# Transformer block: differential attention, convolution mixing and product-key expert layer

A Trainium2 kernel in Tile, and a series of changes to it. Each change is traced through the code, then its result is given.

The kernel normalises 512 tokens plus 16 meta tokens, runs differential attention with a convolution branch, and then a product-key expert layer over 128 by 128 experts. Most matrix products use fp16 high and low halves, with three matmuls for each block of the contraction. Token tile 0 gathers its chosen expert rows by indirect DMA through `g_issue` and `g_use`, while tiles 1 to 3 are computed densely: `finish_topk` builds gate weights into `gscr`, `u_prod` computes the expert activations, and the final loop accumulates into six `po` banks. Tile pools give out slots by tag and semaphores follow each tile's reads and writes. `issue_after` adds ordering edges on one engine so that the side work falls behind chosen instructions.

## The inputs

The reference program's inputs, by name, type and shape:

~~~text
x: float32 [1, 512, 1024]
meta_tokens: float32 [16, 1024]
ln_in_g: float32 [1024]
ln_in_b: float32 [1024]
rel_bias: float32 [32, 4]
w_in: float32 [1, 1024, 3072]
conv_w: float32 [1, 3, 512]
lambda_q1: float32 [1, 64]
lambda_k1: float32 [1, 64]
lambda_q2: float32 [1, 64]
lambda_k2: float32 [1, 64]
subln_g: float32 [1, 128]
w_out: float32 [1, 1024, 1024]
ln1_g: float32 [1, 1024]
ln1_b: float32 [1, 1024]
peer_w_q: float32 [1, 1024, 2048]
peer_sub_keys: float32 [1, 8, 2, 128, 128]
peer_u: float32 [1, 16384, 1024]
peer_v: float32 [1, 16384, 1024]
ln2_g: float32 [1, 1024]
ln2_b: float32 [1, 1024]
~~~

## The kernel

This version passes the check below.

~~~python
import math
from contextlib import ExitStack
import numpy as np
import concourse.bass as bass
import concourse.tile as tile
from concourse import mybir
F32 = mybir.dt.float32
F16 = mybir.dt.float16
I32 = mybir.dt.int32
U32 = mybir.dt.uint32
AF = mybir.ActivationFunctionType
OP = mybir.AluOpType
AX = mybir.AxisListType
P = 128
D = 1024
KT = D // P
NM = 16
T = 512
NT = T // P
L = NM + T
H = 4
DK = 64
PH = 8
NK = 128
K = 16
ALPHA = 2.0 ** 0.25
EPS = 1e-5
NEG = -1e30
LAM0 = 0.8 - 0.6 * math.exp(0.0)
WS = 256.0
GS = 64.0
RW = 655
NB = 32
DT = 3
TD = DT * P
CT = 32
TB = 8
LAG = 4
LATE = 4
GG = 4
NSP = 36
NR = 20
SIDE = 3.1
def _bcast(ap, n):
    return bass.AP(tensor=ap.tensor, offset=ap.offset, ap=[[0, P], [1, n]])
def build(tc, A, out):
    nc = tc.nc
    V, S, G, PE, SY = nc.vector, nc.scalar, nc.gpsimd, nc.tensor, nc.sync
    PSUM, DRAM = bass.MemoryType.PSUM, bass.MemoryType.DRAM
    st = ExitStack()
    per = st.enter_context(tc.tile_pool(name="per", bufs=1))
    small = st.enter_context(tc.tile_pool(name="small", bufs=4))
    dram = st.enter_context(tc.tile_pool(name="dram", bufs=1, space=DRAM))
    psA = st.enter_context(tc.tile_pool(name="psA", bufs=2, space=PSUM))
    ps_ = st.enter_context(ExitStack())
    psB = ps_.enter_context(tc.tile_pool(name="psB", bufs=6, space=PSUM))
    def bank(dt=F32):
        return psB.tile([P, 512 if dt == F32 else 1024], dt, name="b" if dt == F32 else "bh", tag="b")
    def bankA():
        return psA.tile([P, 512], F32, name="pa")
    x1 = [per.tile([P, D], F32, name=f"x1_{i}") for i in range(NT)]
    tTh = per.tile([P, KT, L], F16, name="tTh")
    tTl = per.tile([P, KT, L], F16, name="tTl")
    ident = per.tile([P, P], F16, name="ident")
    mhalf = per.tile([P, 1], F32, name="mhalf")
    V.memset(mhalf, -0.5)
    def rstd(var, n, eps):
        ve = small.tile([P, 1], F32, name="ve")
        y = small.tile([P, 1], F32, name="ry")
        t = small.tile([P, 1], F32, name="rt")
        V.tensor_scalar(ve[:n], var, eps, None, op0=OP.add)
        G.tensor_tensor(y[:n], ve[:n], mhalf[:n], op=OP.pow)
        V.scalar_tensor_tensor(t[:n], y[:n], y[:n], ve[:n], op0=OP.mult, op1=OP.mult)
        V.tensor_scalar(t[:n], t[:n], -0.5, 1.5, op0=OP.mult, op1=OP.add)
        V.tensor_tensor(y[:n], y[:n], t[:n], op=OP.mult)
        return y
    def layer_norm(x, n, g, b, pool_add, act_norm=False, halves=None):
        stt = small.tile([P, 2, 6], F32, name="bst")
        mv = small.tile([P, 2], F32, name="bmv")
        for c in range(2):
            V.bn_stats(stt[:n, c, :], x[:n, c * 512:(c + 1) * 512])
        V.bn_aggr(mv[:n], stt[:n])
        r = rstd(mv[:n, 1:2], n, EPS)
        if halves:
            for c in range(2):
                cs = slice(c * 512, c * 512 + 512)
                y = x[:n, cs]
                V.tensor_scalar(y, y, mv[:n, 0:1], r[:n], op0=OP.subtract, op1=OP.mult)
                V.tensor_tensor(y, y, g[:n, cs], op=OP.mult)
                V.tensor_tensor(y, y, b[:n, cs], op=OP.add)
                halves(cs)
            return
        if act_norm:
            mr = small.tile([P, 1], F32, name="mr")
            V.scalar_tensor_tensor(mr[:n], mv[:n, 0:1], -1.0, r[:n], op0=OP.mult, op1=OP.mult)
            S.activation(x[:n], x[:n], AF.Identity, bias=mr[:n], scale=r[:n])
        else:
            V.tensor_scalar(x[:n], x[:n], mv[:n, 0:1], r[:n], op0=OP.subtract, op1=OP.mult)
        V.tensor_tensor(x[:n], x[:n], g[:n], op=OP.mult)
        (G if pool_add else V).tensor_tensor(x[:n], x[:n], b[:n], op=OP.add)
    def split(hi, lo, src, scale):
        S.activation(hi, src, AF.Copy, scale=scale)
        V.scalar_tensor_tensor(lo, src, scale, hi, op0=OP.mult, op1=OP.subtract)
    def split_pool(hi, lo, src, scale):
        S.activation(src, src, AF.Copy, scale=scale)
        S.activation(hi, src, AF.Copy)
        G.tensor_tensor(lo, src, hi, op=OP.subtract)
    rw = ExitStack()
    wst = rw.enter_context(tc.tile_pool(name="wst", bufs=3, side="right"))
    def split_rows(x, n, pool, lo_eng):
        xh = pool.tile([P, D], F16, name="xh")
        xl = pool.tile([P, D], F16, name="xl")
        S.activation(xh[:n], x[:n], AF.Copy)
        lo_eng.tensor_tensor(xl[:n], x[:n], xh[:n], op=OP.subtract)
        return xh, xl
    def rows_to_T(xs, n, c0, dve=False):
        for s, d in zip(xs, (tTh, tTl)):
            p = bank(F16).rearrange("p (k t) -> p k t", k=KT)
            for k in range(KT):
                PE.transpose(p[:, k, :n], s[:n, k * P:(k + 1) * P], ident[:n, :n])
            (S.copy if d is tTh and not dve else V.tensor_copy)(d[:, :, c0:c0 + n], p[:, :, :n])
    def load_w(src, nb, pool=False):
        wh = wst.tile([P, KT, 512], F16, name="wh")
        wl = wst.tile([P, KT, 512], F16, name="wl")
        for j in range(4):
            w = wst.tile([P, 2, 512], F32, name="w", bufs=4)
            s = slice(j * 2, j * 2 + 2)
            SY.dma_start(w, src[nb, :, s, :])
            (split_pool if pool else split)(wh[:, s, :], wl[:, s, :], w, WS)
        return wh, wl
    def mm3(o, lh, ll, rh, rl, nk, first=True, last=True):
        n = 0
        for k in range(nk):
            for a, b in ((lh, rh), (lh, rl), (ll, rh)):
                m = PE.matmul(o, a(k), b(k), start=first and n == 0, stop=last and n == 3 * nk - 1)
                n += 1
        return m
    def top16(o, oi, x, tmp):
        V.max(o[:, 0:8], x)
        V.max_index(oi[:, 0:8], o[:, 0:8], x)
        V.match_replace(out=tmp, in_to_replace=o[:, 0:8], in_values=x, imm_value=-3.0e38)
        V.max(o[:, 8:16], tmp)
        V.max_index(oi[:, 8:16], o[:, 8:16], tmp)
    with ExitStack() as s1:
        q = s1.enter_context(tc.tile_pool(name="q", bufs=1))
        lnv = [q.tile([P, D], F32, name=f"lnv{j}") for j in range(2)]
        xm = q.tile([NM, D], F32, name="xm", tag="gc")
        SY.dma_start(x1[0], A["x"][0:P, :])
        SY.dma_start(lnv[0], _bcast(A["ln_in_g"], D))
        SY.dma_start(lnv[1], _bcast(A["ln_in_b"], D))
        SY.dma_start(ident, A["ident"])
        SY.dma_start(x1[1], A["x"][P:2 * P, :])
        bias = [q.tile([P, L], F32, name=f"bias{h}") for h in range(H)]
        lam = q.tile([P, 1], F32, name="lam")
        ld = q.tile([P, 2], F32, name="ld")
        sg = q.tile([P, P], F32, name="sg")
        cw = q.tile([P, 4, 3], F32, name="cw")
        wk = s1.enter_context(tc.tile_pool(name="wk", bufs=2))
        lv = wk.tile([P, 4, DK], F32, name="lv", tag="y", bufs=1)
        qh = q.tile([P, H, T], F16, name="qh")
        ql = q.tile([P, H, T], F16, name="ql")
        kh = q.tile([P, H, L], F16, name="kh")
        kl = q.tile([P, H, L], F16, name="kl")
        vh = q.tile([P, NT, T], F16, name="vh")
        vl = q.tile([P, NT, T], F16, name="vl")
        vmh = q.tile([NM, T], F16, name="vmh")
        vml = q.tile([NM, T], F16, name="vml")
        mixh = q.tile([P, KT, T], F16, name="mixh")
        mixl = q.tile([P, KT, T], F16, name="mixl")
        gc = q.tile([P, 4, 2 + T], F32, name="gc", tag="gc")
        def projT(w, c, r0, r1):
            p = bank()
            cs = slice(c * P, (c + 1) * P)
            mm3(p[:, :r1 - r0], lambda k: w[0][:, k, cs], lambda k: w[1][:, k, cs],
                lambda k: tTh[:, k, r0:r1], lambda k: tTl[:, k, r0:r1], KT)
            return p[:, :r1 - r0]
        W = {}
        def tile_v(i):
            n = NM if i < 0 else P
            r0 = 0 if i < 0 else NM + i * P
            x = xm if i < 0 else x1[i]
            if i == 0:
                xh = wk.tile([P, D], F16, name="xh")
                xl = wk.tile([P, D], F16, name="xl")
                def half(cs):
                    S.activation(xh[:, cs], x[:, cs], AF.Copy)
                    V.tensor_tensor(xl[:, cs], x[:, cs], xh[:, cs], op=OP.subtract)
                layer_norm(x, n, *lnv, pool_add=False, halves=half)
                rows_to_T((xh, xl), n, r0)
            else:
                layer_norm(x, n, *lnv, pool_add=i > 1, act_norm=i > 0)
                rows_to_T(split_rows(x, n, wk, G if i > 1 else V), n, r0)
            if "v" not in W:
                W["v"] = load_w(A["w_in"], 2)
                SY.dma_start(xm, A["meta_tokens"])
                for k in range(2, NT):
                    SY.dma_start(x1[k], A["x"][k * P:(k + 1) * P, :])
            wv = W["v"]
            p = bank()
            mm3(p[:n], lambda k: tTh[:, k, r0:r0 + n], lambda k: tTl[:, k, r0:r0 + n],
                lambda k: wv[0][:, k, :], lambda k: wv[1][:, k, :], KT)
            if i < 0:
                split(vmh, vml, p[:n], 1.0 / WS)
            else:
                split(vh[:, i, :], vl[:, i, :], p[:n], 1.0 / WS)
        for i in (0, 1, 2, 3, -1):
            tile_v(i)
        wkk = load_w(A["w_in"], 1)
        oh = wk.tile([NB + 1, RW], F32, name="bkt", tag="lg")
        SY.dma_start(oh, A["bucket"])
        rb = wk.tile([NB + 1, H], F32, name="rb", bufs=1)
        V.memset(rb[NB:NB + 1, :], NEG)
        SY.dma_start(rb[:NB, :], A["rel_bias"])
        row = wk.tile([H, RW], F32, name="row", tag="lg")
        for c0, c1 in ((0, 512), (512, RW)):
            p = bank()
            PE.matmul(p[:H, :c1 - c0], rb, oh[:, c0:c1], start=True, stop=True)
            S.copy(row[:, c0:c1], p[:H, :c1 - c0])
        drow = dram.tile([H, RW], F32, name="drow")
        scr = dram.tile([H, P, RW], F32, name="scr")
        S.dma_start(drow, row)
        dr, sk = drow[:, :], scr[:, :, :]
        G.dma_start(scr, bass.AP(tensor=dr.tensor, offset=dr.offset, ap=[[RW, H], [0, P], [1, RW]]))
        for h in range(H):
            G.dma_start(bias[h], bass.AP(tensor=sk.tensor, offset=sk.offset + h * P * RW + 127,
                                         ap=[[RW - 1, P], [1, L]]))
        for j, n in enumerate(("lambda_q1", "lambda_k1", "lambda_q2", "lambda_k2")):
            SY.dma_start(lv[:, j, :], _bcast(A[n], DK))
        SY.dma_start(sg, _bcast(A["subln_g"], P))
        SY.dma_start(cw, A["conv_w"])
        wq_ = load_w(A["w_in"], 0)
        for h in range(H):
            split(kh[:, h, :NM], kl[:, h, :NM], projT(wkk, h, 0, NM), 1.0 / WS)
            split(kh[:, h, NM:], kl[:, h, NM:], projT(wkk, h, NM, L), 1.0 / WS)
        SY.dma_start(lnv[0], _bcast(A["ln1_g"], D))
        SY.dma_start(lnv[1], _bcast(A["ln1_b"], D))
        for i in range(NT):
            S.activation(x1[i], x1[i], AF.Copy, scale=ALPHA)
        for j in range(2):
            V.scalar_tensor_tensor(lv[:, 2 * j, :], lv[:, 2 * j, :], 1.0, lv[:, 2 * j + 1, :],
                                   op0=OP.mult, op1=OP.mult, accum_out=ld[:, j:j + 1])
        S.activation(ld, ld, AF.Exp)
        V.tensor_tensor(lam, ld[:, 0:1], ld[:, 1:2], op=OP.subtract)
        V.tensor_scalar(lam, lam, LAM0, None, op0=OP.add)
        V.tensor_scalar(sg, sg, 1.0 - LAM0, None, op0=OP.mult)
        for h in range(H):
            split(qh[:, h, :], ql[:, h, :], projT(wq_, h, NM, L), 1.0 / WS)
        def conv_gc(c):
            if c == 0:
                W["gc"] = load_w(A["w_in"], 4, pool=True)
            S.activation(gc[:, c, :2], projT(W["gc"], c, NM - 2, NM), AF.Copy, scale=1.0 / WS)
            S.activation(gc[:, c, 2:], projT(W["gc"], c, NM, L), AF.Copy, scale=1.0 / WS)
        def conv_z(c):
            if c == 0:
                W["z"] = load_w(A["w_in"], 5, pool=True)
            for s, r0, r1 in ((slice(0, 2), NM - 2, NM), (slice(2, 2 + T), NM, L)):
                V.scalar_tensor_tensor(gc[:, c, s], projT(W["z"], c, r0, r1), 1.0 / WS, gc[:, c, s],
                                       op0=OP.mult, op1=OP.mult)
        def conv_gb(c):
            if c == 0:
                W["gb"] = load_w(A["w_in"], 3, pool=True)
            y = wk.tile([P, T], F32, name="y", bufs=1)
            V.tensor_scalar(y, gc[:, c, 2:], cw[:, c, 2:3], None, op0=OP.mult)
            V.scalar_tensor_tensor(y, gc[:, c, 1:1 + T], cw[:, c, 1:2], y, op0=OP.mult, op1=OP.add)
            V.scalar_tensor_tensor(y, gc[:, c, :T], cw[:, c, 0:1], y, op0=OP.mult, op1=OP.add)
            V.scalar_tensor_tensor(y, projT(W["gb"], c, NM, L), 1.0 / WS, y, op0=OP.mult, op1=OP.mult)
            S.activation(mixh[:, 4 + c, :], y, AF.Copy)
            V.tensor_tensor(mixl[:, 4 + c, :], y, mixh[:, 4 + c, :], op=OP.subtract)
        def out_proj(i, nb):
            for b in range(2):
                if ("wo", b) not in W:
                    W["wo", b] = load_w(A["w_out"], b, pool=True)
            p = bank()
            w = W["wo", nb]
            ts = slice(i * P, (i + 1) * P)
            mm3(p, lambda k: mixh[:, k, ts], lambda k: mixl[:, k, ts],
                lambda k: w[0][:, k, :], lambda k: w[1][:, k, :], KT)
            c = slice(nb * 512, nb * 512 + 512)
            V.scalar_tensor_tensor(x1[i][:, c], p, 1.0 / WS, x1[i][:, c], op0=OP.mult, op1=OP.add)
            if nb == 1:
                last = i >= 2
                layer_norm(x1[i], P, *lnv, pool_add=not last, act_norm=not last)
                W["x", i] = split_rows(x1[i], P, wk, V if last else G)
        def out_T(i):
            rows_to_T(W["x", i], P, NM + i * P, dve=i == NT - 1)
            if i:
                S.activation(x1[i], x1[i], AF.Copy, scale=ALPHA)
        pp_, pt_, o_ = {}, {}, {}
        def att_a(i, h):
            c0 = 384 - P * i
            w = NM + P * (i + 1)
            lg = wk.tile([P, 2, L], F32, name="lg")
            qs = slice(i * P, (i + 1) * P)
            for m in range(2):
                r = slice(m * DK, (m + 1) * DK)
                for f0 in range(0, w, 512):
                    f1 = min(w, f0 + 512)
                    p = bankA()
                    mm3(p[:, :f1 - f0], lambda k: qh[r, h, qs], lambda k: ql[r, h, qs],
                        lambda k: kh[r, h, f0:f1], lambda k: kl[r, h, f0:f1], 1)
                    V.scalar_tensor_tensor(lg[:, m, f0:f1], p[:, :f1 - f0], DK ** -0.5,
                                           bias[h][:, c0 + f0:c0 + f1], op0=OP.mult, op1=OP.add)
            nm = small.tile([P, 2], F32, name="nm")
            z = small.tile([P, 2], F32, name="z")
            V.tensor_reduce(nm, lg[:, :, :w], axis=AX.X, op=OP.max, negate=True)
            for m in range(2):
                S.activation(lg[:, m, :w], lg[:, m, :w], AF.Exp, bias=nm[:, m:m + 1],
                             accum_out=z[:, m:m + 1])
            ph = wk.tile([P, 2, L], F16, name="ph", bufs=3)
            pl = wk.tile([P, 2, L], F16, name="pl")
            S.activation(ph[:, :, :w], lg[:, :, :w], AF.Copy)
            G.tensor_tensor(pl[:, :, :w], lg[:, :, :w], ph[:, :, :w], op=OP.subtract)
            pp_[i, h] = ph, pl, z
        def att_t(i, h):
            nb = i + 1
            ph, pl, z = pp_.pop((i, h))
            pT = wk.tile([P, 2, 2, NT, P], F16, name="pT")
            pTm = wk.tile([NM, 2, 2, P], F16, name="pTm")
            tm = bank(F16).rearrange("p (a m t) -> p a m t", a=4, m=2)
            for a, s in enumerate((ph, pl)):
                t = bank(F16).rearrange("p (m b t) -> p m b t", m=2, b=4)
                for m in range(2):
                    PE.transpose(tm[:NM, a, m, :], s[:, m, :NM], ident)
                    for b in range(nb):
                        PE.transpose(t[:, m, b, :], s[:, m, NM + b * P:NM + (b + 1) * P], ident)
                (S.copy if a == 0 else V.tensor_copy)(pT[:, a, :, :nb, :], t[:, :, :nb, :])
            S.copy(pTm, tm[:NM, :2])
            pt_[i, h] = pT, pTm, z
        def att_b(i, h):
            nb = i + 1
            pT, pTm, z = pt_.pop((i, h))
            po = bank()
            hs = slice(h * P, (h + 1) * P)
            for m in range(2):
                o = po[:, m * P:(m + 1) * P]
                mm3(o, lambda k: pTm[:, 0, m, :], lambda k: pTm[:, 1, m, :],
                    lambda k: vmh[:, hs], lambda k: vml[:, hs], 1, last=False)
                mm3(o, lambda k: pT[:, 0, m, k, :], lambda k: pT[:, 1, m, k, :],
                    lambda k: vh[:, k, hs], lambda k: vl[:, k, hs], nb, first=False)
            rz = small.tile([P, 2], F32, name="rz")
            V.reciprocal(rz, z)
            V.tensor_tensor(rz[:, 1:2], rz[:, 1:2], lam, op=OP.mult)
            o0 = wk.tile([P, P], F32, name="o0")
            o1 = wk.tile([P, P], F32, name="o1")
            V.tensor_scalar(o1, po[:, P:2 * P], rz[:, 1:2], None, op0=OP.mult)
            V.scalar_tensor_tensor(o0, po[:, :P], rz[:, 0:1], o1, op0=OP.mult, op1=OP.subtract)
            ss = small.tile([P, 1], F32, name="ss")
            V.scalar_tensor_tensor(o1, o0, 1.0 / P, o0, op0=OP.mult, op1=OP.mult, accum_out=ss)
            r = rstd(ss, P, EPS)
            V.scalar_tensor_tensor(o0, o0, r, sg, op0=OP.mult, op1=OP.mult)
            oh_ = wk.tile([P, 2, P], F16, name="ohl")
            S.activation(oh_[:, 0, :], o0, AF.Copy)
            V.tensor_tensor(oh_[:, 1, :], o0, oh_[:, 0, :], op=OP.subtract)
            o_[i, h] = oh_
        def att_c(i, h):
            oh_ = o_.pop((i, h))
            t = bank(F16)
            for a in range(2):
                PE.transpose(t[:, a * P:(a + 1) * P], oh_[:, a, :], ident)
            S.copy(mixh[:, h, i * P:(i + 1) * P], t[:, :P])
            V.tensor_copy(mixl[:, h, i * P:(i + 1) * P], t[:, P:2 * P])
        units = [(i, h) for i in range(NT) for h in range(H)]
        fill = [(f, (c,)) for f in (conv_gc, conv_z, conv_gb) for c in range(4)]
        fill += [(out_proj, (0, 0)), (out_proj, (0, 1)),
                 (out_proj, (1, 0)), (lambda: (out_proj(1, 1), out_T(0)), ())]
        att_a(*units[0])
        att_a(*units[1])
        for n, u in enumerate(units):
            if n + 2 < len(units):
                att_a(*units[n + 2])
            att_t(*u)
            if fill:
                f, args = fill.pop(0)
                f(*args)
            att_b(*u)
            if n:
                att_c(*units[n - 1])
        for i in range(2, NT):
            for nb in range(2):
                if (i, nb) == (NT - 1, 0):
                    att_c(*units[-1])
                out_proj(i, nb)
            out_T(i - 1)
        wqs = {0: load_w(A["w_q"], 0)}
        pq0 = [bank() for _ in range(4)]
        def pq_mm(w, pq, r0, r1):
            for c in range(4):
                cs = slice(c * P, (c + 1) * P)
                mm3(pq[c][:, r0:r1], lambda k: w[0][:, k, cs], lambda k: w[1][:, k, cs],
                    lambda k: tTh[:, k, NM + r0:NM + r1], lambda k: tTl[:, k, NM + r0:NM + r1], KT)
        pq_mm(wqs[0], pq0, 0, 384)
        out_T(NT - 1)
        pq_mm(wqs[0], pq0, 384, 512)
    per2 = st.enter_context(tc.tile_pool(name="per2", bufs=1))
    iot = per2.tile([P, NK], F16, name="iot", tag="g0")
    SY.dma_start(iot, A["iota"])
    svt = per2.tile([P, NT, PH, 2, K], F32, name="svt", tag="g1")
    sv = [svt[:, i] for i in range(NT)]
    iv = [per2.tile([P, PH, 2, K], U32, name=f"iv{i}") for i in range(NT)]
    gscr = dram.tile([DT, P // CT, P, NK, CT], F32, name="gscr")
    ascr = dram.tile([NK, P, TD], F32, name="ascr")
    i16 = per2.tile([P, K, K], F16, name="i16")
    SY.dma_start(i16, A["iota16"])
    idx = per2.tile([P, P], I32, name="idx")
    gat = per2.tile([P, P], F32, name="gat")
    gact = per2.tile([P, P], F32, name="gact")
    acc = per2.tile([P, D], F32, name="acc")
    up = st.enter_context(tc.tile_pool(name="up", bufs=2))
    actp = st.enter_context(tc.tile_pool(name="actp", bufs=NR))
    lastu = [None]
    apair = [None]
    UHL = {}
    def u_load(n1):
        uf = up.tile([P, KT, NK], F32, name="uf", bufs=5)
        SY.dma_start(uf, A["uT"][n1])
        uh = up.tile([P, KT, NK], F16, name="uh", bufs=3)
        ul = up.tile([P, KT, NK], F16, name="ul", bufs=3)
        split(uh, ul, uf, WS)
        UHL[n1] = uh, ul
    def u_prod(n1):
        if n1 not in UHL:
            u_load(n1)
        uh, ul = UHL.pop(n1)
        p = bankA()
        lastu[0] = mm3(p[:, :TD], lambda k: uh[:, k, :], lambda k: ul[:, k, :],
                       lambda k: tTh[:, k, NM + P:], lambda k: tTl[:, k, NM + P:], KT)
        if n1 % 2 == 0:
            apair[0] = actp.tile([P, 2, TD], F32, name="act", bufs=NR // 2)
        a = apair[0][:, n1 % 2, :]
        S.activation(a, p[:, :TD], AF.Gelu, scale=1.0 / WS)
        return a
    ACT = {}
    def u_first(n1):
        if n1 not in UHL:
            u_load(n1)
        if n1 + 1 < NSP + NR:
            u_load(n1 + 1)
        ACT[n1] = u_prod(n1)
        if n1 < NSP:
            del ACT[n1]
            if n1 % 2:
                G.dma_start(ascr[n1 - 1:n1 + 1].rearrange("n p t -> p n t"), apair[0])
    with ExitStack() as s5:
        kp = s5.enter_context(tc.tile_pool(name="kp", bufs=1, side="right"))
        keyh = kp.tile([P, PH, 2, NK], F16, name="keyh")
        keyl = kp.tile([P, PH, 2, NK], F16, name="keyl")
        for hf in range(4):
            kf = kp.tile([P, 2, 2, NK], F32, name="kf")
            SY.dma_start(kf, A["keysT"][:, 2 * hf:2 * hf + 2])
            split(keyh[:, 2 * hf:2 * hf + 2], keyl[:, 2 * hf:2 * hf + 2], kf, WS)
        for nb in range(4):
            if nb < 3:
                wqs[nb + 1] = load_w(A["w_q"], nb + 1, pool=True)
            w = wqs.pop(nb)
            if nb == 0:
                pq = pq0
            else:
                pq = [bank() for _ in range(4)]
                pq_mm(w, pq, 0, 512)
            todo = []
            for hh in range(2):
                h = nb * 2 + hh
                pqh = kp.tile([P, 2, T], F16, name="pqh", bufs=2)
                pql = kp.tile([P, 2, T], F16, name="pql", bufs=2)
                for j in range(2):
                    split(pqh[:, j, :], pql[:, j, :], pq[2 * hh + j], 1.0 / WS)
                for i in range(NT):
                    ts = slice(i * P, (i + 1) * P)
                    p = bankA()
                    for j in range(2):
                        mm3(p[:, j * NK:(j + 1) * NK], lambda k: pqh[:, j, ts], lambda k: pql[:, j, ts],
                            lambda k: keyh[:, h, j, :], lambda k: keyl[:, h, j, :], 1)
                    sc = kp.tile([P, 2, NK], F32, name="sc", bufs=8)
                    S.activation(sc, p[:, :2 * NK].rearrange("p (j n) -> p j n", j=2), AF.Copy,
                                 scale=1.0 / WS)
                    todo.append((h, i, sc))
            for n, (h, i, sc) in enumerate(todo):
                if nb == 3 and n % 3 == 0:
                    u_first(n // 3)
                s2 = kp.tile([P, 2, NK], F32, name="s2", bufs=2)
                for j in range(2):
                    top16(sv[i][:, h, j], iv[i][:, h, j], sc[:, j], s2[:, j])
    rw.close()
    gw = st.enter_context(tc.tile_pool(name="gw", bufs=5))
    tk = ExitStack()
    tkp = tk.enter_context(tc.tile_pool(name="tkp", bufs=1, side="right"))
    NC_ = 80
    def finish_topk(i):
        cand = tkp.tile([P, PH, NC_], F32, name="cand")
        c2 = tkp.tile([P, PH, NC_], F32, name="c2", tag="soh")
        a_, b_ = sv[i][:, :, 0, :], sv[i][:, :, 1, :]
        V.tensor_tensor(cand[:, :, :16], a_[:, :, 0:1].to_broadcast([P, PH, 16]), b_, op=OP.add)
        V.tensor_tensor(cand[:, :, 16:72].rearrange("p h (a b) -> p h a b", a=7),
                        a_[:, :, 1:8].unsqueeze(3).to_broadcast([P, PH, 7, 8]),
                        b_[:, :, 0:8].unsqueeze(2).to_broadcast([P, PH, 7, 8]), op=OP.add)
        V.tensor_tensor(cand[:, :, 72:], a_[:, :, 8:], b_[:, :, 0:1].to_broadcast([P, PH, 8]), op=OP.add)
        sc = tkp.tile([P, PH, K], F32, name="tsc")
        ci = tkp.tile([P, PH, K], U32, name="tci")
        for h in range(PH):
            top16(sc[:, h], ci[:, h], cand[:, h], c2[:, h])
            if h % 4 == 3:
                yield 3.0
        t = [tkp.tile([P, PH, K], U32, name=f"ti{j}") for j in range(2)]
        fs = tkp.tile([P, 4, PH, K], F32, name="tf", tag="cand")
        f = [fs[:, j] for j in range(4)]
        V.tensor_scalar(t[0], ci, 3, None, op0=OP.logical_shift_right)
        V.tensor_scalar(t[1], ci, 7, None, op0=OP.bitwise_and)
        V.tensor_copy(f[0], t[0])
        V.tensor_copy(f[1], t[1])
        V.scalar_tensor_tensor(f[2], f[0], 9.0, f[1], op0=OP.is_equal, op1=OP.mult)
        V.tensor_tensor(f[1], f[1], f[2], op=OP.subtract)
        V.tensor_scalar(f[3], f[0], 1.0, 8.0, op0=OP.is_equal, op1=OP.mult)
        ab = tkp.tile([P, 2, PH, K], F16, name="ab")
        V.tensor_tensor(ab[:, 1], f[1], f[3], op=OP.add)
        V.tensor_scalar(f[0], f[0], -1.0, 0.0, op0=OP.add, op1=OP.max)
        V.tensor_tensor(ab[:, 0], f[0], f[2], op=OP.add)
        ivh = tkp.tile([P, PH, 2, K], F16, name="ivh")
        V.tensor_copy(ivh, iv[i])
        yield 2.0
        sel = [tkp.tile([P, PH, K], F16, name=f"sel{j}") for j in range(2)]
        for j in range(2):
            o = tkp.tile([P, PH, K, K], F16, name="soh", tag="soh")
            V.tensor_tensor(o, ab[:, j].unsqueeze(2).to_broadcast([P, PH, K, K]),
                            i16.unsqueeze(1).to_broadcast([P, PH, K, K]), op=OP.is_equal)
            (V if i <= 1 else G).tensor_tensor(
                o, o, ivh[:, :, j, :].unsqueeze(3).to_broadcast([P, PH, K, K]), op=OP.mult)
            for m in (8, 4, 2):
                V.tensor_tensor(o[:, :, :m, :], o[:, :, :m, :], o[:, :, m:2 * m, :], op=OP.add)
            V.tensor_tensor(sel[j], o[:, :, 0, :], o[:, :, 1, :], op=OP.add)
            yield 2.6
        d = tkp.tile([P, PH, K], F32, name="td")
        V.tensor_tensor(d, sc, sc[:, :, 0:1].to_broadcast([P, PH, K]), op=OP.subtract)
        S.activation(d, d, AF.Exp)
        z = tkp.tile([P, PH], F32, name="tz")
        V.tensor_reduce(z, d, axis=AX.X, op=OP.add)
        V.reciprocal(z, z)
        V.tensor_tensor(d, d, z.unsqueeze(2).to_broadcast([P, PH, K]), op=OP.mult)
        fl = lambda x: x.rearrange("p h k -> p (h k)")
        if i == 0:
            V.tensor_copy(gat, fl(d))
            V.scalar_tensor_tensor(fl(f[0]), fl(sel[0]), float(NK), fl(sel[1]), op0=OP.mult, op1=OP.add)
            V.tensor_copy(idx, fl(f[0]))
            yield 1.2
            return
        gh = tkp.tile([P, 2, P], F16, name="gh")
        S.activation(gh[:, 0, :], fl(d), AF.Copy, scale=GS)
        V.scalar_tensor_tensor(gh[:, 1, :], fl(d), GS, gh[:, 0, :], op0=OP.mult, op1=OP.subtract)
        yield 4.2 if i == 1 else 1.2
        p = bank(F16)
        for j, s in enumerate((fl(sel[0]), fl(sel[1]), gh[:, 0, :], gh[:, 1, :])):
            with tc.issue_after(lastu[0].ins):
                PE.transpose(p[:, j * P:(j + 1) * P], s, ident)
        gT = tkp.tile([P, 4, P, 2], F16, name="gT", bufs=2)
        S.copy(gT, p[:, :4 * P].rearrange("p (a b) -> p a b", a=4).unsqueeze(3).to_broadcast([P, 4, P, 2]))
        yield 1.2
        pairs = lambda x: x.rearrange("p t (m e) -> p t m e", e=2)
        mid = lambda x: x.unsqueeze(2).to_broadcast([P, TB, NK // 2, 2])
        row = iot.unsqueeze(1).to_broadcast([P, TB, NK]).rearrange("p t (m e) -> p t m e", e=2)
        stg = None
        prev = []
        def expand(o1, rh, rl, stg, b0):
            for t0 in range(0, TB, 4):
                pg = bank()
                for tt in range(4):
                    for r, fl_ in ((rh, True), (rl, False)):
                        PE.matmul(pg[:, tt * NK:(tt + 1) * NK], r[:, t0 + tt, :], o1[:, t0 + tt, :],
                                  start=fl_, stop=not fl_)
                S.copy(stg[:, :, b0 + t0:b0 + t0 + 4].rearrange("p n t -> p t n"),
                       pg.rearrange("p (t n) -> p t n", t=4))
        def flush():
            c, b0, o1, rh, rl, stg = prev.pop(0)
            with tc.issue_after(lastu[0].ins):
                expand(o1, rh, rl, stg, b0)
            if b0 + TB == CT:
                G.dma_start(gscr[i - 1, c], stg)
        for c in range(P // CT):
            for b0 in range(0, CT, TB):
                if b0 == 0:
                    stg = tkp.tile([P, NK, CT], F32, name="stg", bufs=2)
                ts = slice(c * CT + b0, c * CT + b0 + TB)
                o1 = tkp.tile([P, TB, NK], F16, name="oh1", bufs=3)
                o2 = tkp.tile([P, TB, NK], F16, name="oh2", bufs=2)
                rh = tkp.tile([P, TB, NK], F16, name="rh", bufs=4)
                rl = tkp.tile([P, TB, NK], F16, name="rl", bufs=4)
                V.tensor_tensor(pairs(o2), row, mid(gT[:, 1, ts]), op=OP.is_equal)
                V.tensor_tensor(pairs(o1), row, mid(gT[:, 0, ts]), op=OP.is_equal)
                V.tensor_tensor(pairs(rh), pairs(o2), mid(gT[:, 2, ts]), op=OP.mult)
                V.tensor_tensor(pairs(rl), pairs(o2), mid(gT[:, 3, ts]), op=OP.mult)
                yield 1.8
                if len(prev) == 2:
                    flush()
                prev.append((c, b0, o1, rh, rl, stg))
        while prev:
            yield 2.5 if i < NT - 1 else 0.5
            flush()
    pend = []
    issued = [0]
    def g_issue():
        k = issued[0]
        if k == 2 * P:
            return
        issued[0] += 1
        j = k % P
        u = gw.tile([P, D], F32, name="grow")
        G.indirect_dma_start(out=u, out_offset=None, in_=A["peer_u" if k < P else "peer_v"],
                             in_offset=bass.IndirectOffsetOnAxis(ap=idx[:, j:j + 1], axis=0))
        pend.append((k, u))
    def g_use():
        k, u = pend.pop(0)
        j = k % P
        if k < P:
            V.scalar_tensor_tensor(u, u, 1.0, x1[0], op0=OP.mult, op1=OP.mult,
                                   accum_out=gact[:, j:j + 1])
            if j == P - 1:
                S.activation(gact, gact, AF.Gelu)
                V.tensor_tensor(gact, gact, gat, op=OP.mult)
        elif j == 0:
            V.tensor_scalar(acc, u, gact[:, 0:1], None, op0=OP.mult)
        else:
            V.scalar_tensor_tensor(acc, u, gact[:, j:j + 1], acc, op0=OP.mult, op1=OP.add)
        return k == 2 * P - 1
    def g_step(mp, mv):
        last = False
        if len(pend) >= LAG or issued[0] == 2 * P and pend:
            with tc.issue_after(mv.ins):
                last = g_use()
        with tc.issue_after(mp.ins):
            g_issue()
        return last
    def side_work():
        for i in (1, 2, 3, 0):
            yield from finish_topk(i)
    side = side_work()
    budget = 0.0
    for n1 in range(3, NSP + NR):
        u_first(n1)
        budget += SIDE
        while budget > 0:
            c = next(side, None)
            if c is None:
                break
            budget -= c
    for _ in side:
        pass
    for _ in range(LAG):
        g_issue()
    tk.close()
    ps_.close()
    psO = st.enter_context(tc.tile_pool(name="psO", bufs=1, space=PSUM))
    vp = st.enter_context(tc.tile_pool(name="vp", bufs=2, side="right"))
    po = [[psO.tile([P, 512], F32, name=f"po{i}{c}") for c in range(2)] for i in range(DT)]
    gb2 = [per2.tile([P, D], F32, name=f"ln2{j}", tag=f"g{j}") for j in range(2)]
    SY.dma_start(gb2[0], _bcast(A["ln2_g"], D))
    SY.dma_start(gb2[1], _bcast(A["ln2_b"], D))
    nsg, nrg = NSP // GG, NR // GG
    sp = list(range(nsg))
    rs = list(range(nsg, nsg + nrg))
    di = list(range(nsg + nrg, NK // GG))
    order = []
    while sp or rs or di:
        for l, n in ((rs, 1), (di, 2), (sp, 1)):
            for _ in range(n):
                if l:
                    order.append(l.pop(0))
    wgt = lambda g: 0.7 if g < nsg else 1.0 if g < nsg + nrg else 2.6
    tot = sum(wgt(g) for g in order)
    gbud = -5.0
    def finish(i):
        x = x1[i]
        bs = small.tile([P, 2, 6], F32, name="bst")
        mv = small.tile([P, 2], F32, name="bmv")
        for c in range(2):
            cs = slice(c * 512, c * 512 + 512)
            V.scalar_tensor_tensor(x[:, cs], po[i - 1][c], 1.0 / (WS * GS), x[:, cs],
                                   op0=OP.mult, op1=OP.add)
            V.bn_stats(bs[:, c, :], x[:, cs])
        V.bn_aggr(mv, bs)
        r = rstd(mv[:, 1:2], P, EPS)
        mr = small.tile([P, 1], F32, name="mr")
        V.scalar_tensor_tensor(mr, mv[:, 0:1], -1.0, r, op0=OP.mult, op1=OP.mult)
        for c in range(2):
            cs = slice(c * 512, c * 512 + 512)
            if c == 0 or i < NT - 1:
                S.activation(x[:, cs], x[:, cs], AF.Identity, bias=mr, scale=r)
            else:
                V.tensor_scalar(x[:, cs], x[:, cs], r, mr, op0=OP.mult, op1=OP.add)
        for c in (1, 0):
            cs = slice(c * 512, c * 512 + 512)
            V.tensor_tensor(x[:, cs], x[:, cs], gb2[0][:, cs], op=OP.mult)
            (V if c and i == NT - 1 else G).tensor_tensor(x[:, cs], x[:, cs], gb2[1][:, cs], op=OP.add)
            SY.dma_start(out[i * P:(i + 1) * P, cs], x[:, cs])
    seq = [g * GG + j for g in order for j in range(GG)]
    late = []
    GR, AL = {}, {}
    def load_g(gi):
        g = order[gi]
        GR[g] = vp.tile([P, DT * (P // CT), GG, CT], F32, name="gr")
        SY.dma_start(GR[g], gscr[:, :, :, g * GG:(g + 1) * GG, :].rearrange("i c p n t -> p (i c) n t"))
    def prep(k):
        n1 = seq[k]
        g, j = divmod(n1, GG)
        if n1 < NSP:
            if j % 2 == 0:
                AL[n1] = vp.tile([P, 2, TD], F32, name="aload")
                SY.dma_start(AL[n1], ascr[n1:n1 + 2].rearrange("n p t -> p n t"))
            ACT[n1] = AL[n1 - j % 2][:, j % 2, :]
        elif n1 >= NSP + NR:
            ACT[n1] = u_prod(n1)
    load_g(0)
    prep(0)
    for k, n1 in enumerate(seq):
        g, j = divmod(n1, GG)
        if j == 1 and k + GG < NK:
            load_g(k // GG + 1)
        if k + 1 < NK:
            prep(k + 1)
        a = ACT.pop(n1)
        vf = vp.tile([P, D], F32, name="vf", bufs=5)
        SY.dma_start(vf, A["vL"][n1])
        vh = vp.tile([P, D], F16, name="pvh", bufs=LATE)
        vl = vp.tile([P, D], F16, name="pvl", bufs=LATE)
        w = vp.tile([P, TD], F32, name="w")
        wh = vp.tile([P, TD], F16, name="wwh", bufs=LATE)
        wl = vp.tile([P, TD], F16, name="wwl", bufs=LATE)
        mv = V.tensor_tensor(w.rearrange("p (c t) -> p c t", t=CT), a.rearrange("p (c t) -> p c t", t=CT),
                             GR[g][:, :, j, :], op=OP.mult)
        S.activation(wh, w, AF.Copy)
        split(vh, vl, vf, WS)
        mark = V.tensor_tensor(wl, w, wh, op=OP.subtract)
        if k < NK - LATE:
            for x, y, f in ((wh, vh, True), (wh, vl, False), (wl, vh, False)):
                for i in range(DT):
                    ts = slice(i * P, (i + 1) * P)
                    for c in range(2):
                        PE.matmul(po[i][c], x[:, ts], y[:, c * 512:(c + 1) * 512],
                                  start=f and k == 0, stop=False)
        else:
            late.append((wh, wl, vh, vl))
        gbud += (2 * P + 5) / (tot * GG * 0.975) * wgt(g)
        while gbud >= 1:
            gbud -= 1
            if g_step(mark, mv):
                gbud = -1e9
                V.scalar_tensor_tensor(x1[0], x1[0], ALPHA, acc, op0=OP.mult, op1=OP.add)
                layer_norm(x1[0], P, *gb2, pool_add=True)
                SY.dma_start(out[0:P, :], x1[0])
    for i in range(DT):
        ts = slice(i * P, (i + 1) * P)
        for c in range(2):
            for k, (wh, wl, vh, vl) in enumerate(late):
                for x, y, l in ((wh, vh, False), (wh, vl, False), (wl, vh, True)):
                    PE.matmul(po[i][c], x[:, ts], y[:, c * 512:(c + 1) * 512],
                              start=False, stop=l and k == len(late) - 1)
        finish(i + 1)
    assert gbud < -1e6
    st.close()
def layout(inp):
    f = lambda n: np.asarray(inp[n])
    a = {}
    a["x"] = f("x")[0]
    a["meta_tokens"] = f("meta_tokens")
    for n in ("ln_in_g", "ln_in_b", "rel_bias"):
        a[n] = f(n)
    for n in ("ln1_g", "ln1_b", "ln2_g", "ln2_b", "subln_g", "lambda_q1", "lambda_k1",
              "lambda_q2", "lambda_k2"):
        a[n] = f(n)[0]
    blk = lambda w: w.reshape(KT, P, -1, 512).transpose(2, 1, 0, 3)
    a["w_in"] = blk(f("w_in")[0])
    a["w_out"] = blk(f("w_out")[0])
    a["conv_w"] = f("conv_w")[0].reshape(3, 4, P).transpose(2, 1, 0)
    a["w_q"] = blk(f("peer_w_q")[0])
    a["keysT"] = f("peer_sub_keys")[0].transpose(3, 0, 1, 2)
    u, v = f("peer_u")[0], f("peer_v")[0]
    a["peer_u"], a["peer_v"] = u, v
    a["uT"] = u.reshape(NK, NK, KT, P).transpose(0, 3, 2, 1)
    a["vL"] = v.reshape(NK, NK, D)
    a["iota"] = np.broadcast_to(np.arange(NK, dtype=np.float16), (P, NK))
    a["iota16"] = np.broadcast_to(np.arange(K, dtype=np.float16)[:, None], (P, K, K))
    a["ident"] = np.eye(P, dtype=np.float16)
    d = 527 - np.arange(RW)
    n = np.maximum(d, 0)
    lg = 16 + (np.log(np.maximum(n, 1).astype(np.float32) / np.float32(16))
               / np.float32(math.log(8)) * np.float32(16)).astype(np.int32)
    bk = np.where(n < 16, n, np.minimum(lg, NB - 1))
    oh = np.zeros((NB + 1, RW), np.float32)
    oh[bk, np.arange(RW)] = d >= 0
    oh[NB] = d < 0
    a["bucket"] = oh
    return {k: np.ascontiguousarray(v) for k, v in a.items()}
def kernel(**inputs):
    import concourse.bacc as _bacc
    from concourse.bass_utils import run_bass_kernel_spmd as _run
    nc = _bacc.Bacc("TRN2", target_bir_lowering=False, num_devices=1)
    arrays = layout(inputs)
    aps = {k: nc.dram_tensor(k, a.shape, mybir.dt.from_np(a.dtype), kind="ExternalInput").ap()
           for k, a in arrays.items()}
    out = nc.dram_tensor("out_0_dram", (T, D), F32, kind="ExternalOutput").ap()
    with tile.TileContext(nc) as tc:
        build(tc, aps, out)
    r = _run(nc, [arrays], core_ids=[0])
    return r.results[0]["out_0_dram"].reshape(1, T, D)
~~~

## The check

Each version is built for the chip and then run in the instruction-level simulator with its race detector on. The run must end, and the outputs must be finite and agree with the reference within bounds. A version can fail by a data race (a PSUM bank conflict among them), a semaphore race, a deadlock, NaN or inf, wrong values, a read of memory that it has not written, or a refusal by the build. The simulator fills memory that was never written with NaN and refuses most reads of bytes that still belong to an earlier tile. Tile gives a tile its slot at its first write; tiles of one tag take their slots in the order in which the code first writes them, while other ready work may be reordered; a deadlock over slots is found when the kernel is built.

## Change 1, to the kernel above

~~~diff
--- before.py
+++ after.py
@@ -392,7 +392,7 @@
         out_T(NT - 1)
         pq_mm(wqs[0], pq0, 384, 512)
     per2 = st.enter_context(tc.tile_pool(name="per2", bufs=1))
-    iot = per2.tile([P, NK], F16, name="iot", tag="g0")
+    iot = per2.tile([P, NK, TB], F16, name="iot", tag="g0")
     SY.dma_start(iot, A["iota"])
     svt = per2.tile([P, NT, PH, 2, K], F32, name="svt", tag="g1")
     sv = [svt[:, i] for i in range(NT)]
@@ -550,12 +550,10 @@
         for j, s in enumerate((fl(sel[0]), fl(sel[1]), gh[:, 0, :], gh[:, 1, :])):
             with tc.issue_after(lastu[0].ins):
                 PE.transpose(p[:, j * P:(j + 1) * P], s, ident)
-        gT = tkp.tile([P, 4, P, 2], F16, name="gT", bufs=2)
-        S.copy(gT, p[:, :4 * P].rearrange("p (a b) -> p a b", a=4).unsqueeze(3).to_broadcast([P, 4, P, 2]))
+        gT = tkp.tile([P, 4, P], F16, name="gT", bufs=2)
+        S.copy(gT, p[:, :4 * P].rearrange("p (a b) -> p a b", a=4))
         yield 1.2
-        pairs = lambda x: x.rearrange("p t (m e) -> p t m e", e=2)
-        mid = lambda x: x.unsqueeze(2).to_broadcast([P, TB, NK // 2, 2])
-        row = iot.unsqueeze(1).to_broadcast([P, TB, NK]).rearrange("p t (m e) -> p t m e", e=2)
+        mid = lambda x: x.unsqueeze(1).to_broadcast([P, NK, TB])
         stg = None
         prev = []
         def expand(o1, rh, rl, stg, b0):
@@ -563,7 +561,7 @@
                 pg = bank()
                 for tt in range(4):
                     for r, fl_ in ((rh, True), (rl, False)):
-                        PE.matmul(pg[:, tt * NK:(tt + 1) * NK], r[:, t0 + tt, :], o1[:, t0 + tt, :],
+                        PE.matmul(pg[:, tt * NK:(tt + 1) * NK], r[:, :, t0 + tt], o1[:, :, t0 + tt],
                                   start=fl_, stop=not fl_)
                 S.copy(stg[:, :, b0 + t0:b0 + t0 + 4].rearrange("p n t -> p t n"),
                        pg.rearrange("p (t n) -> p t n", t=4))
@@ -578,14 +576,14 @@
                 if b0 == 0:
                     stg = tkp.tile([P, NK, CT], F32, name="stg", bufs=2)
                 ts = slice(c * CT + b0, c * CT + b0 + TB)
-                o1 = tkp.tile([P, TB, NK], F16, name="oh1", bufs=3)
-                o2 = tkp.tile([P, TB, NK], F16, name="oh2", bufs=2)
-                rh = tkp.tile([P, TB, NK], F16, name="rh", bufs=4)
-                rl = tkp.tile([P, TB, NK], F16, name="rl", bufs=4)
-                V.tensor_tensor(pairs(o2), row, mid(gT[:, 1, ts]), op=OP.is_equal)
-                V.tensor_tensor(pairs(o1), row, mid(gT[:, 0, ts]), op=OP.is_equal)
-                V.tensor_tensor(pairs(rh), pairs(o2), mid(gT[:, 2, ts]), op=OP.mult)
-                V.tensor_tensor(pairs(rl), pairs(o2), mid(gT[:, 3, ts]), op=OP.mult)
+                o1 = tkp.tile([P, NK, TB], F16, name="oh1", bufs=4)
+                o2 = tkp.tile([P, NK, TB], F16, name="oh2", bufs=2)
+                rh = tkp.tile([P, NK, TB], F16, name="rh", bufs=4)
+                rl = tkp.tile([P, NK, TB], F16, name="rl", bufs=4)
+                V.tensor_tensor(o2, iot, mid(gT[:, 1, ts]), op=OP.is_equal)
+                G.tensor_tensor(rl, o2, mid(gT[:, 3, ts]), op=OP.mult)
+                V.tensor_tensor(rh, o2, mid(gT[:, 2, ts]), op=OP.mult)
+                V.tensor_tensor(o1, iot, mid(gT[:, 0, ts]), op=OP.is_equal)
                 yield 1.8
                 if len(prev) == 2:
                     flush()
@@ -725,12 +723,12 @@
         mv = V.tensor_tensor(w.rearrange("p (c t) -> p c t", t=CT), a.rearrange("p (c t) -> p c t", t=CT),
                              GR[g][:, :, j, :], op=OP.mult)
         S.activation(wh, w, AF.Copy)
+        mark = G.tensor_tensor(wl, w, wh, op=OP.subtract)
         split(vh, vl, vf, WS)
-        mark = V.tensor_tensor(wl, w, wh, op=OP.subtract)
         if k < NK - LATE:
-            for x, y, f in ((wh, vh, True), (wh, vl, False), (wl, vh, False)):
-                for i in range(DT):
-                    ts = slice(i * P, (i + 1) * P)
+            for i in range(DT):
+                ts = slice(i * P, (i + 1) * P)
+                for x, y, f in ((wh, vh, True), (wh, vl, False), (wl, vh, False)):
                     for c in range(2):
                         PE.matmul(po[i][c], x[:, ts], y[:, c * 512:(c + 1) * 512],
                                   start=f and k == 0, stop=False)
@@ -774,7 +772,7 @@
     a["peer_u"], a["peer_v"] = u, v
     a["uT"] = u.reshape(NK, NK, KT, P).transpose(0, 3, 2, 1)
     a["vL"] = v.reshape(NK, NK, D)
-    a["iota"] = np.broadcast_to(np.arange(NK, dtype=np.float16), (P, NK))
+    a["iota"] = np.broadcast_to(np.arange(NK, dtype=np.float16)[:, None], (P, NK, TB))
     a["iota16"] = np.broadcast_to(np.arange(K, dtype=np.float16)[:, None], (P, K, K))
     a["ident"] = np.eye(P, dtype=np.float16)
     d = 527 - np.arange(RW)
~~~

This change stores the one-hot tiles as `[P, NK, TB]` with a matching `iota`, moves the `rl` product and the `wl` subtraction to GpSimd, gives `oh1` four slots, and makes `i` the outer loop of the `po` matmuls. Two things are to be checked: whether `r[:, :, t0 + tt]` and `o1[:, :, t0 + tt]` pick one token's full row, and whether each `po[i][c]` starts exactly once.

`iot` holds `n` at `[p, n, t]`, and `mid` repeats the eight values `gT[:, j, ts]` along `NK`. So `o2[p, n, t]` is 1 only where `n` is the pair's second index, `rh` and `rl` scale it by the gate halves, and `o1` marks the first index. The token is the last dimension. `r[:, :, t0 + tt]` fixes it at 0 to 7 and leaves `[128, 128]` at a step of 8 elements, as does `o1[:, :, t0 + tt]`, so each matmul fills its 128 by 128 block of `pg`.

`start=f and k == 0` is true only for `(wh, vh)` at `k == 0`, which comes first for each `i`, once per `c`: six starts for six `po` tiles. Each tile is one bank, and the Trainium skill's page "PSUM — Partial Sum Buffer" says a starting matmul clears only its own bank's bits.

`iot` needs 2,048 of tag `g0`'s 4,096 bytes. Two `gT` slots shrink by 1,024 bytes each, and the fourth `oh1` slot takes those 2,048. `rl` is a product and `wl` a subtraction, both with SBUF operands only, and GpSimd can compute them. `mark` is now a GpSimd instruction, so `issue_after(mp.ins)` holds the gathers behind it; it waits for `w`, `wh` and a `wwl` slot freed by the matmuls four iterations back, all traced earlier, so no circle closes.

Verdict: it passes the check.

Result: the version passed the check.

## Change 2, to the kernel above

~~~diff
--- before.py
+++ after.py
@@ -481,7 +481,7 @@
                 for j in range(2):
                     top16(sv[i][:, h, j], iv[i][:, h, j], sc[:, j], s2[:, j])
     rw.close()
-    gw = st.enter_context(tc.tile_pool(name="gw", bufs=5))
+    gw = st.enter_context(tc.tile_pool(name="gw", bufs=LAG))
     tk = ExitStack()
     tkp = tk.enter_context(tc.tile_pool(name="tkp", bufs=1, side="right"))
     NC_ = 80
~~~

This change sets the slot count of the `gw` pool to `LAG`, so `grow` has four slots where it had five. Two things are to be checked: whether `g_step` traces the `g_use` that reads the oldest `grow` tile before the `g_issue` that needs its slot, and whether the `issue_after` edges on `mv` and `mark` close no cycle with the wait for that slot.

`for _ in range(LAG): g_issue()` fills the four slots with rows 0 to 3. In step `s`, counted from 0, `pend` holds four entries, so `g_use` pops and reads row `s`, and `g_issue` then asks for row `s + 4`. With four slots that row takes the slot of row `s`, whose one reader is the VectorE instruction just traced in `g_use`. Row 255 is issued in step 251; steps 252 to 255 then empty `pend`, as `issued[0] == 2 * P and pend` allows.

The edge on `mv` puts `g_use` behind an instruction traced earlier in the same iteration. `mark` is a VectorE instruction and the gather belongs to GpSimd; `issue_after` draws edges only on its own instruction's engine, so the gather gets none. Gather `s + 4` waits for `g_use` of row `s`, which waits for gather `s` and `mv`, and `mv` reads only `a` and `gr`, neither of which depends on a gather. Every wait leads to an earlier instruction, so no circle closes and all 256 rows are consumed.

Verdict: it passes the check.

Result: the version passed the check.

## Change 3, to the kernel above

~~~diff
--- before.py
+++ after.py
@@ -580,8 +580,8 @@
                 ts = slice(c * CT + b0, c * CT + b0 + TB)
                 o1 = tkp.tile([P, TB, NK], F16, name="oh1", bufs=3)
                 o2 = tkp.tile([P, TB, NK], F16, name="oh2", bufs=2)
-                rh = tkp.tile([P, TB, NK], F16, name="rh", bufs=4)
-                rl = tkp.tile([P, TB, NK], F16, name="rl", bufs=4)
+                rh = tkp.tile([P, TB, NK], F16, name="rh", bufs=3)
+                rl = tkp.tile([P, TB, NK], F16, name="rl", bufs=3)
                 V.tensor_tensor(pairs(o2), row, mid(gT[:, 1, ts]), op=OP.is_equal)
                 V.tensor_tensor(pairs(o1), row, mid(gT[:, 0, ts]), op=OP.is_equal)
                 V.tensor_tensor(pairs(rh), pairs(o2), mid(gT[:, 2, ts]), op=OP.mult)
~~~

This change cuts the slots of `rh` and `rl` in `finish_topk` from four to three. Two things are to be checked: whether three slots cover the entries held in `prev` plus the one being written, and whether the `flush` whose matmuls read the oldest `rh` and `rl` is traced before the write that reuses their slots, with its `issue_after` edge closing no cycle.

The loop in `finish_topk` writes batch `n` into fresh `rh` and `rl` tiles, yields, flushes one entry if `len(prev) == 2`, and appends batch `n`. While batch `n` is written, `prev` holds `n - 2` and `n - 1`. That makes three live tiles per tag, for three slots; `oh1` already runs with three under the same pattern.

Batch `n` takes the slots of batch `n - 3`. That entry is popped by `flush` in iteration `n - 1`, so `expand`'s eight tokens of matmuls, its only readers, are traced before the two `V.tensor_tensor` writes of batch `n`. At the end of each `i`, `while prev:` flushes what remains, so the next tile's 16 batches find every earlier reader already traced.

The `issue_after(lastu[0].ins)` edge holds those matmuls behind the last matmul of the latest `u_prod`, also traced earlier, whose `uh` and `ul` come from still earlier splits. The VectorE write waits for a flush, the flush for `lastu[0]`, and that for older work. Each edge points back in the trace, so no circle closes.

Verdict: it passes the check.

Result: the version passed the check.

## Change 4, on top of change 2

~~~diff
--- before.py
+++ after.py
@@ -35,7 +35,7 @@
 TD = DT * P
 CT = 32
 TB = 8
-LAG = 4
+LAG = 3
 LATE = 4
 GG = 4
 NSP = 36
@@ -397,7 +397,7 @@
     svt = per2.tile([P, NT, PH, 2, K], F32, name="svt", tag="g1")
     sv = [svt[:, i] for i in range(NT)]
     iv = [per2.tile([P, PH, 2, K], U32, name=f"iv{i}") for i in range(NT)]
-    gscr = dram.tile([DT, P // CT, P, NK, CT], F32, name="gscr")
+    gscr = dram.tile([P, NK // GG, DT * (P // CT), GG * CT], F32, name="gscr")
     ascr = dram.tile([NK, P, TD], F32, name="ascr")
     i16 = per2.tile([P, K, K], F16, name="i16")
     SY.dma_start(i16, A["iota16"])
@@ -572,7 +572,7 @@
             with tc.issue_after(lastu[0].ins):
                 expand(o1, rh, rl, stg, b0)
             if b0 + TB == CT:
-                G.dma_start(gscr[i - 1, c], stg)
+                G.dma_start(gscr[:, :, (i - 1) * (P // CT) + c, :], stg.rearrange("p (g j) t -> p g (j t)", j=GG))
         for c in range(P // CT):
             for b0 in range(0, CT, TB):
                 if b0 == 0:
@@ -596,36 +596,38 @@
     pend = []
     issued = [0]
     def g_issue():
-        k = issued[0]
-        if k == 2 * P:
+        j = issued[0]
+        if j == P:
             return
         issued[0] += 1
-        j = k % P
-        u = gw.tile([P, D], F32, name="grow")
-        G.indirect_dma_start(out=u, out_offset=None, in_=A["peer_u" if k < P else "peer_v"],
+        uv = gw.tile([P, 2 * D], F32, name="grow")
+        G.indirect_dma_start(out=uv, out_offset=None, in_=A["peer_uv"],
                              in_offset=bass.IndirectOffsetOnAxis(ap=idx[:, j:j + 1], axis=0))
-        pend.append((k, u))
-    def g_use():
-        k, u = pend.pop(0)
-        j = k % P
-        if k < P:
-            V.scalar_tensor_tensor(u, u, 1.0, x1[0], op0=OP.mult, op1=OP.mult,
-                                   accum_out=gact[:, j:j + 1])
-            if j == P - 1:
-                S.activation(gact, gact, AF.Gelu)
-                V.tensor_tensor(gact, gact, gat, op=OP.mult)
-        elif j == 0:
-            V.tensor_scalar(acc, u, gact[:, 0:1], None, op0=OP.mult)
+        pend.append((j, uv))
+    def g_dot():
+        j, uv = pend[0]
+        c = gact[:, j:j + 1]
+        V.scalar_tensor_tensor(uv[:, :D], uv[:, :D], 1.0, x1[0], op0=OP.mult, op1=OP.mult, accum_out=c)
+        S.activation(c, c, AF.Gelu)
+        S.activation(c, c, AF.Copy, scale=gat[:, j:j + 1])
+    def g_acc():
+        j, uv = pend.pop(0)
+        c = gact[:, j:j + 1]
+        if j == 0:
+            V.tensor_scalar(acc, uv[:, D:], c, None, op0=OP.mult)
         else:
-            V.scalar_tensor_tensor(acc, u, gact[:, j:j + 1], acc, op0=OP.mult, op1=OP.add)
-        return k == 2 * P - 1
-    def g_step(mp, mv):
+            V.scalar_tensor_tensor(acc, uv[:, D:], c, acc, op0=OP.mult, op1=OP.add)
+        return j == P - 1
+    turn = [0]
+    def g_step(mv):
         last = False
-        if len(pend) >= LAG or issued[0] == 2 * P and pend:
-            with tc.issue_after(mv.ins):
-                last = g_use()
-        with tc.issue_after(mp.ins):
-            g_issue()
+        with tc.issue_after(mv.ins):
+            if turn[0] % 2 == 0:
+                g_dot()
+            else:
+                last = g_acc()
+                g_issue()
+        turn[0] += 1
         return last
     def side_work():
         for i in (1, 2, 3, 0):
@@ -695,7 +697,7 @@
     def load_g(gi):
         g = order[gi]
         GR[g] = vp.tile([P, DT * (P // CT), GG, CT], F32, name="gr")
-        SY.dma_start(GR[g], gscr[:, :, :, g * GG:(g + 1) * GG, :].rearrange("i c p n t -> p (i c) n t"))
+        SY.dma_start(GR[g].rearrange("p c n t -> p (c n t)"), gscr[:, g].rearrange("p c m -> p (c m)"))
     def prep(k):
         n1 = seq[k]
         g, j = divmod(n1, GG)
@@ -726,7 +728,7 @@
                              GR[g][:, :, j, :], op=OP.mult)
         S.activation(wh, w, AF.Copy)
         split(vh, vl, vf, WS)
-        mark = V.tensor_tensor(wl, w, wh, op=OP.subtract)
+        V.tensor_tensor(wl, w, wh, op=OP.subtract)
         if k < NK - LATE:
             for x, y, f in ((wh, vh, True), (wh, vl, False), (wl, vh, False)):
                 for i in range(DT):
@@ -736,10 +738,10 @@
                                   start=f and k == 0, stop=False)
         else:
             late.append((wh, wl, vh, vl))
-        gbud += (2 * P + 5) / (tot * GG * 0.975) * wgt(g)
+        gbud += (2 * P + 2) / (tot * GG * 0.975) * wgt(g)
         while gbud >= 1:
             gbud -= 1
-            if g_step(mark, mv):
+            if g_step(mv):
                 gbud = -1e9
                 V.scalar_tensor_tensor(x1[0], x1[0], ALPHA, acc, op0=OP.mult, op1=OP.add)
                 layer_norm(x1[0], P, *gb2, pool_add=True)
@@ -771,7 +773,7 @@
     a["w_q"] = blk(f("peer_w_q")[0])
     a["keysT"] = f("peer_sub_keys")[0].transpose(3, 0, 1, 2)
     u, v = f("peer_u")[0], f("peer_v")[0]
-    a["peer_u"], a["peer_v"] = u, v
+    a["peer_uv"] = np.concatenate([u, v], axis=1)
     a["uT"] = u.reshape(NK, NK, KT, P).transpose(0, 3, 2, 1)
     a["vL"] = v.reshape(NK, NK, D)
     a["iota"] = np.broadcast_to(np.arange(NK, dtype=np.float16), (P, NK))
~~~

This change gathers `peer_u` and `peer_v` rows together as `peer_uv`, alternates `g_dot` and `g_acc` with `LAG` at three, and regroups `gscr` by `GG`. Two things are to be checked: whether three `grow` slots of `2 * D` floats fit in SBUF beside the pools open with `gw`, and whether `g_acc` finishes with a row before `g_issue` refills its slot.

Per partition, with tiles padded to 32 bytes, the pools open below `gw` take 33,568 bytes (`per`), 1,408 (`small`), 18,432 (`per2`), 32,768 (`up`) and 30,720 (`actp`): 116,896. `grow` is now `[P, 2 * D]` floats, 8,192 bytes, and three slots make 24,576, so 141,472 are taken when `tkp` is placed.

`tkp` needs 32,768 for two `stg` slots, 6,144 for `oh1`, 4,096 for `oh2`, 8,192 each for `rh` and `rl`, 4,096 for `gT` and 11,296 for its remaining tags: 74,784. The sum is 216,256 bytes. The Trainium skill's page "SBUF — State Buffer" leaves about 208 KiB of the 224 KiB after descriptor scratch, which is 212,992 bytes. `tkp` is open together with `gw` until `tk.close()`, so neither can use the other's bytes.

The slot order itself holds: `g_acc` pops row `j` and reads `uv[:, D:]` before `g_issue` asks for row `j + 3`, which takes that slot. It never comes to run, because `tkp` is more than 3,000 bytes too large for what is left.

Verdict: the build refuses it.

Result: the version was refused by the build.

~~~text
ValueError: Not enough space for pool "tkp" with 73.03125 kb per partition, max_allocated=0 in MemoryType.SB. There was 69.6875 kb per partition left
  Pool allocated at kernel.py:486
  line 801, in kernel: build(tc, aps, out)
  line 758, in build: st.close()
~~~

## Change 5, on top of change 3

~~~diff
--- before.py
+++ after.py
@@ -35,7 +35,7 @@
 TD = DT * P
 CT = 32
 TB = 8
-LAG = 4
+LAG = 3
 LATE = 4
 GG = 4
 NSP = 36
@@ -397,7 +397,7 @@
     svt = per2.tile([P, NT, PH, 2, K], F32, name="svt", tag="g1")
     sv = [svt[:, i] for i in range(NT)]
     iv = [per2.tile([P, PH, 2, K], U32, name=f"iv{i}") for i in range(NT)]
-    gscr = dram.tile([DT, P // CT, P, NK, CT], F32, name="gscr")
+    gscr = dram.tile([P, NK // GG, DT * (P // CT), GG * CT], F32, name="gscr")
     ascr = dram.tile([NK, P, TD], F32, name="ascr")
     i16 = per2.tile([P, K, K], F16, name="i16")
     SY.dma_start(i16, A["iota16"])
@@ -481,7 +481,7 @@
                 for j in range(2):
                     top16(sv[i][:, h, j], iv[i][:, h, j], sc[:, j], s2[:, j])
     rw.close()
-    gw = st.enter_context(tc.tile_pool(name="gw", bufs=5))
+    gw = st.enter_context(tc.tile_pool(name="gw", bufs=LAG))
     tk = ExitStack()
     tkp = tk.enter_context(tc.tile_pool(name="tkp", bufs=1, side="right"))
     NC_ = 80
@@ -572,7 +572,7 @@
             with tc.issue_after(lastu[0].ins):
                 expand(o1, rh, rl, stg, b0)
             if b0 + TB == CT:
-                G.dma_start(gscr[i - 1, c], stg)
+                G.dma_start(gscr[:, :, (i - 1) * (P // CT) + c, :], stg.rearrange("p (g j) t -> p g (j t)", j=GG))
         for c in range(P // CT):
             for b0 in range(0, CT, TB):
                 if b0 == 0:
@@ -596,36 +596,38 @@
     pend = []
     issued = [0]
     def g_issue():
-        k = issued[0]
-        if k == 2 * P:
+        j = issued[0]
+        if j == P:
             return
         issued[0] += 1
-        j = k % P
-        u = gw.tile([P, D], F32, name="grow")
-        G.indirect_dma_start(out=u, out_offset=None, in_=A["peer_u" if k < P else "peer_v"],
+        uv = gw.tile([P, 2 * D], F32, name="grow")
+        G.indirect_dma_start(out=uv, out_offset=None, in_=A["peer_uv"],
                              in_offset=bass.IndirectOffsetOnAxis(ap=idx[:, j:j + 1], axis=0))
-        pend.append((k, u))
-    def g_use():
-        k, u = pend.pop(0)
-        j = k % P
-        if k < P:
-            V.scalar_tensor_tensor(u, u, 1.0, x1[0], op0=OP.mult, op1=OP.mult,
-                                   accum_out=gact[:, j:j + 1])
-            if j == P - 1:
-                S.activation(gact, gact, AF.Gelu)
-                V.tensor_tensor(gact, gact, gat, op=OP.mult)
-        elif j == 0:
-            V.tensor_scalar(acc, u, gact[:, 0:1], None, op0=OP.mult)
+        pend.append((j, uv))
+    def g_dot():
+        j, uv = pend[0]
+        c = gact[:, j:j + 1]
+        V.scalar_tensor_tensor(uv[:, :D], uv[:, :D], 1.0, x1[0], op0=OP.mult, op1=OP.mult, accum_out=c)
+        S.activation(c, c, AF.Gelu)
+        S.activation(c, c, AF.Copy, scale=gat[:, j:j + 1])
+    def g_acc():
+        j, uv = pend.pop(0)
+        c = gact[:, j:j + 1]
+        if j == 0:
+            V.tensor_scalar(acc, uv[:, D:], c, None, op0=OP.mult)
         else:
-            V.scalar_tensor_tensor(acc, u, gact[:, j:j + 1], acc, op0=OP.mult, op1=OP.add)
-        return k == 2 * P - 1
-    def g_step(mp, mv):
+            V.scalar_tensor_tensor(acc, uv[:, D:], c, acc, op0=OP.mult, op1=OP.add)
+        return j == P - 1
+    turn = [0]
+    def g_step(mv):
         last = False
-        if len(pend) >= LAG or issued[0] == 2 * P and pend:
-            with tc.issue_after(mv.ins):
-                last = g_use()
-        with tc.issue_after(mp.ins):
-            g_issue()
+        with tc.issue_after(mv.ins):
+            if turn[0] % 2 == 0:
+                g_dot()
+            else:
+                last = g_acc()
+                g_issue()
+        turn[0] += 1
         return last
     def side_work():
         for i in (1, 2, 3, 0):
@@ -695,7 +697,7 @@
     def load_g(gi):
         g = order[gi]
         GR[g] = vp.tile([P, DT * (P // CT), GG, CT], F32, name="gr")
-        SY.dma_start(GR[g], gscr[:, :, :, g * GG:(g + 1) * GG, :].rearrange("i c p n t -> p (i c) n t"))
+        SY.dma_start(GR[g].rearrange("p c n t -> p (c n t)"), gscr[:, g].rearrange("p c m -> p (c m)"))
     def prep(k):
         n1 = seq[k]
         g, j = divmod(n1, GG)
@@ -726,7 +728,7 @@
                              GR[g][:, :, j, :], op=OP.mult)
         S.activation(wh, w, AF.Copy)
         split(vh, vl, vf, WS)
-        mark = V.tensor_tensor(wl, w, wh, op=OP.subtract)
+        V.tensor_tensor(wl, w, wh, op=OP.subtract)
         if k < NK - LATE:
             for x, y, f in ((wh, vh, True), (wh, vl, False), (wl, vh, False)):
                 for i in range(DT):
@@ -736,10 +738,10 @@
                                   start=f and k == 0, stop=False)
         else:
             late.append((wh, wl, vh, vl))
-        gbud += (2 * P + 5) / (tot * GG * 0.975) * wgt(g)
+        gbud += (2 * P + 2) / (tot * GG * 0.975) * wgt(g)
         while gbud >= 1:
             gbud -= 1
-            if g_step(mark, mv):
+            if g_step(mv):
                 gbud = -1e9
                 V.scalar_tensor_tensor(x1[0], x1[0], ALPHA, acc, op0=OP.mult, op1=OP.add)
                 layer_norm(x1[0], P, *gb2, pool_add=True)
@@ -771,7 +773,7 @@
     a["w_q"] = blk(f("peer_w_q")[0])
     a["keysT"] = f("peer_sub_keys")[0].transpose(3, 0, 1, 2)
     u, v = f("peer_u")[0], f("peer_v")[0]
-    a["peer_u"], a["peer_v"] = u, v
+    a["peer_uv"] = np.concatenate([u, v], axis=1)
     a["uT"] = u.reshape(NK, NK, KT, P).transpose(0, 3, 2, 1)
     a["vL"] = v.reshape(NK, NK, D)
     a["iota"] = np.broadcast_to(np.arange(NK, dtype=np.float16), (P, NK))
~~~

This change fetches `peer_u` and `peer_v` rows in one `peer_uv` gather, splits the use into `g_dot` and `g_acc`, sets `LAG` and the `gw` slots to three, and regroups `gscr`. Two things are to be checked: whether the double-width `grow` slots fit in SBUF while `tkp` is open, and whether the `gscr` write and the `load_g` read address the same elements.

`grow` is `[P, 2 * D]` floats, 8,192 bytes, so three slots take 24,576. With `rh` and `rl` at three slots, as in the version it starts from, `tkp` needs 70,688. Together they take 95,264, the same as 20,480 plus 74,784 in the kernel at the top. The pools `per`, `small`, `per2`, `up` and `actp` add 116,896, giving 212,160 bytes, below the 208 KiB (212,992) that the Trainium skill's page "SBUF — State Buffer" leaves after descriptor scratch.

The write puts `stg[p, 4g + j, t]` at `gscr[p, g, (i - 1) * 4 + c, 32j + t]`; both sides are `[128, 32, 128]`. `load_g` reads `gscr[:, g]`, 12 by 128 values, into `GR[g]` as `(c n t)`, so `GR[g][p, cc, j, t]` is the gate of expert row `4g + j`, matching the 12 by 32 view of `a`.

Steps alternate `g_dot` and `g_acc`: 256 steps for 128 rows, against a budget of 258 / 0.975 - 5 = 259.6. `g_acc` reads `uv[:, D:]` of row `j` before `g_issue` reuses its slot for row `j + 3`. The edges on `mv` and the waits for `gact` and for slots all lead to instructions traced earlier, so no circle closes. `vp`, which opens after `tkp` is closed, needs 64,512 bytes, less than `tkp`.

Verdict: it passes the check.

Result: the version passed the check.
